# A change to a kernel

A Trainium2 kernel in Tile. Each change is traced through the code before it is run; then its result is given, and at the end why.

## The inputs

From the reference program:

~~~python
D_MODEL = 1024
BATCH = 1
SEQ = 512
DEPTH = 2
HGRN_WIDTH = D_MODEL // 2
HGRN_HEAD_DIM = 128
HGRN_HEADS = HGRN_WIDTH // HGRN_HEAD_DIM
HGRN_CHUNK = 64
HGRN_PROJ = 4 * HGRN_WIDTH
RWKV_WIDTH = D_MODEL // 2
RWKV_HEAD_DIM = 64
RWKV_HEADS = RWKV_WIDTH // RWKV_HEAD_DIM
RWKV_DECAY_LORA = 64
RWKV_AAA_LORA = 64
RWKV_GATE_LORA = 128
RWKV_LN_EPS = 64e-5
RWKV_PROJ = 3 * RWKV_WIDTH + RWKV_DECAY_LORA + RWKV_AAA_LORA + RWKV_GATE_LORA
AR_PROJ = HGRN_PROJ + RWKV_PROJ
ATTN_HEADS = 8
ATTN_HEAD_DIM = D_MODEL // ATTN_HEADS
MOBA_BLOCK = 256
MOBA_TOPK = 3
MOBA_QCHUNK = 64
ROPE_THETA = 10000.0
D_FF = 4 * D_MODEL
PLE_DIM = 256
N_EVEN = (DEPTH + 1) // 2
N_ODD = DEPTH // 2
NORM_EPS = 1e-6
kernel_name = 'hybrid_hgrn2_rwkv7_moba_trunk'
_drawn_inputs = setup_inputs
def setup_inputs(seed: int = 0) -> dict:
    key = jax.random.key(seed)
    ks = iter(jax.random.split(key, 40))
    def normal(shape, scale):
        return jax.random.normal(next(ks), shape, jnp.float32) * scale
    def gain(shape):
        return 1.0 + normal(shape, 0.05)
    D = D_MODEL
    mix_w = HGRN_WIDTH + RWKV_WIDTH
    return {
        'x': normal((BATCH, SEQ, D), 1.0),
        'p': normal((DEPTH, BATCH, SEQ, PLE_DIM), 1.0),
        'attn_norm': gain((DEPTH, D)),
        'mlp_norm': gain((DEPTH, D)),
        'w_in_ar': normal((N_EVEN, D, AR_PROJ), D ** -0.5),
        'w_out_ar': normal((N_EVEN, mix_w, D), mix_w ** -0.5),
        'hgrn_lb': normal((DEPTH + 1, HGRN_WIDTH), 0.5),
        'hgrn_onorm': gain((N_EVEN, HGRN_WIDTH)),
        'rwkv_mu': jax.random.uniform(next(ks), (N_EVEN, RWKV_PROJ), jnp.float32),
        'rwkv_w0': jax.random.uniform(next(ks), (N_EVEN, RWKV_WIDTH), jnp.float32, -3.0, 1.0),
        'rwkv_w2': normal((N_EVEN, RWKV_DECAY_LORA, RWKV_WIDTH), 0.1 * RWKV_DECAY_LORA ** -0.5),
        'rwkv_a0': normal((N_EVEN, RWKV_WIDTH), 0.5),
        'rwkv_a2': normal((N_EVEN, RWKV_AAA_LORA, RWKV_WIDTH), 0.1 * RWKV_AAA_LORA ** -0.5),
        'rwkv_g2': normal((N_EVEN, RWKV_GATE_LORA, RWKV_WIDTH), RWKV_GATE_LORA ** -0.5),
        'rwkv_kk': 0.85 + normal((N_EVEN, RWKV_WIDTH), 0.05),
        'rwkv_ka': 1.0 + normal((N_EVEN, RWKV_WIDTH), 0.05),
        'rwkv_rk': normal((N_EVEN, RWKV_WIDTH), 0.1),
        'rwkv_ln_w': gain((N_EVEN, RWKV_WIDTH)),
        'rwkv_ln_b': normal((N_EVEN, RWKV_WIDTH), 0.02),
        'w_qkv': normal((N_ODD, D, 3 * D), D ** -0.5),
        'w_o_attn': normal((N_ODD, D, D), D ** -0.5),
        'q_norm': gain((N_ODD, ATTN_HEAD_DIM)),
        'k_norm': gain((N_ODD, ATTN_HEAD_DIM)),
        'w_up': normal((DEPTH, D, D_FF), D ** -0.5),
        'w_down': normal((DEPTH, D_FF, D), D_FF ** -0.5),
        'ple_proj': normal((DEPTH, PLE_DIM, D), PLE_DIM ** -0.5),
        'ple_norm': gain((DEPTH, D)),
        'ple_gate': normal((DEPTH, D, D), D ** -0.5),
    }
def setup_inputs(seed=0):
    import zlib
    import numpy as np
    out = dict(_drawn_inputs(seed))
    spreads = {}
    factors = {'hgrn_lb': 3.842,
     'hgrn_onorm': 2.952,
     'rwkv_w2': 8.0,
     'rwkv_a2': 4.176,
     'rwkv_kk': 8.0,
     'rwkv_ka': 3.068,
     'rwkv_ln_w': 3.198,
     'rwkv_ln_b': 7.805,
     'q_norm': 8.0,
     'k_norm': 8.0,
     'ple_norm': 2.725}
    for name, (base, spread) in spreads.items():
        noise = np.random.default_rng([zlib.crc32(name.encode()), seed]).standard_normal(out[name].shape)
        drawn = base * np.exp(spread * noise) if base else spread * noise
        out[name] = jnp.asarray(drawn.astype(out[name].dtype))
    for name, factor in factors.items():
        out[name] = (out[name] * factor).astype(out[name].dtype)
    return out
~~~

## The kernel

This version passes the check below. Parts that the changes do not touch are left out, as marked.

~~~python
import math
from contextlib import ExitStack
import numpy as np
import concourse.bass as bass
import concourse.tile as tile
from concourse import mybir
from concourse._compat import with_exitstack
F32 = mybir.dt.float32
F32R = mybir.dt.float32r
F16 = mybir.dt.float16
BF16 = mybir.dt.bfloat16
I32 = mybir.dt.int32
U8 = mybir.dt.uint8
AF = mybir.ActivationFunctionType
OP = mybir.AluOpType
# ... lines 16 to 23 stand in the diff
NJ = S // P
KAPPA = math.exp(-0.5)
EPS = 1e-6
# ... lines 27 to 29 left out
VEC = {}
# ... lines 31 to 45 left out
def host_constants():
    c = np.zeros((P, NCST), np.float32)
    def put(name, a):
        o, n = CST[name]
        c[:, o:o + n] = a.reshape(P, n)
    i = np.arange(P)
    s, t = i[:, None], i[None, :]
    same = (s // 64) == (t // 64)
# ... lines 54 to 74 left out
W_ORDER = ([("in", c) for c in range(N_IN)] + [("ple0", c) for c in range(2)] + [("out", c) for c in range(8)]
           + [("mlp0", c) for c in range(64)] + [("gate0", c) for c in range(8)]
# ... lines 77 to 82 stand in the diff
    seq = [("u", 0)]
    for g in range(1, NG):
        seq += [("u", g), ("d", g - 1)]
    return seq + [("d", NG - 1)]
def host_weights(inp):
    def tiles(w):
        k, n = w.shape
        c = WU * P // k
        return w.reshape(k // P, P, n // c, c).transpose(2, 1, 0, 3).reshape(n // c, P, WU)
    out = np.empty((NW, P, WU), np.float32)
    def put(name, blocks):
# ... lines 94 to 104 stand in the diff
        order += [hp, 8 + hp, 16 + hp]
    put("qkv", [qkv[c] for c in order])
    put("o", tiles(inp["w_o_attn"][0]))
# ... lines 108 to 117 left out
def host_vectors(inp):
    v = np.zeros((P, NVEC), np.float32)
    def put(name, a):
        o, n = VEC[name]
        v[:, o:o + n] = a.reshape(n, P).T
# ... lines 123 to 138 left out
@with_exitstack
def trunk(ctx, tc, wts, xT, pT, vecs, lora, cst, rope, out, upto="all", dbg=None, mode=None):
# ... lines 141 to 155 stand in the diff
        o, _ = VEC[name]
        return (vec if t is None else t)[:, o + i:o + i + 1]
# ... lines 158 to 160 left out
    ident = cc("ident")
    vech = const.tile([P, NVEC], F32, name="vech")
    V.tensor_scalar(vech, vec, 0.5, None, op0=OP.mult)
    ones = const.tile([P, 1], F32, name="ones")
    V.memset(ones, 1.0)
    id16 = const.tile([P, P], F16, name="id16")
    V.tensor_copy(id16, ident)
# ... lines 168 to 199 stand in the diff
        a = small.tile([P, n], F32, name=f"ra_{tag}")
        V.tensor_scalar(a.bitcast(I32), m.bitcast(I32), 1, None, op0=OP.logical_shift_right)
        V.tensor_scalar(y.bitcast(I32), a.bitcast(I32), -1.0, MAGIC, op0=OP.mult, op1=OP.add)
        for _ in range(3):
            V.tensor_mul(a, y, y)
            V.scalar_tensor_tensor(a, a, -0.5, m, op0=OP.mult, op1=OP.mult)
# ... lines 206 to 213 stand in the diff
        else:
            A.activation(h, src, AF.Copy, scale=scale)
            V.scalar_tensor_tensor(l, src, scale, h.bitcast(F32), op0=OP.mult, op1=OP.subtract)
        return h, l
    class Stats:
        def __init__(self, n, cols=1, width=512):
            self.n, self.cols, self.i = n, cols, 0
            self.ps = pst.tile([P, 512], F32, name="pst")
        def add(self, sq, rhs):
            for j in range(NJ):
                T.matmul(self.ps[:, j * self.cols:(j + 1) * self.cols], sq[:, j * P:(j + 1) * P], rhs,
                         start=(self.i == 0 and j == 0), stop=(self.i == self.n - 1),
                         skip_group_check=True)
            self.i += 1
        def rs(self, scale, eps, tag, floor=None):
            c = NJ * self.cols
            m = small.tile([P, c], F32, name=f"m_{tag}")
            if floor is None:
                V.tensor_scalar(m, self.ps[:, :c], scale, eps, op0=OP.mult, op1=OP.add)
# ... lines 233 to 238 stand in the diff
            full = nrm.tile([P, S], F32, name="bc")
            V.tensor_copy(full.rearrange("p (c w) -> p c w", w=P // cols),
                          rt[:, :, None].to_broadcast([P, NJ * cols, P // cols]))
        for j in range(NJ):
            lhs = full[:, j * P:(j + 1) * P] if cols > 1 else rt[:, j:j + 1].to_broadcast([P, P])
# ... lines 244 to 255 stand in the diff
        def E(name="e", bufs=EB, shape=None, dt=F32):
            return ex.tile(shape or [P, S], dt, name=name, bufs=bufs)
        def Hh():
# ... lines 259 to 268 stand in the diff
            nc.scalar.dma_start(t, cst[:, CST[nm][0]:CST[nm][0] + S])
            t16 = mp.tile([P, S], BF16, name=nm)
            G.tensor_copy(t16, t)
# ... lines 272 to 292 left out
        c1 = mp.tile([P, 4], F32, name="c1")
        V.tensor_scalar(c1, lb, 0.5, 0.5, op0=OP.mult, op1=OP.add)
        c2 = mp.tile([P, 4], F32, name="c2")
# ... lines 296 to 314 stand in the diff
        lwa = mp.tile([P, S], F32, name="lwa")
        sg = mp.tile([P, S], F32, name="sg")
        def lora_evac(i, ps):
            r = mixed(12 + i, ps, "e")
            if i == 0:
                A.activation(lwa[:64], r[:64], AF.Tanh)
                V.tensor_copy(lwa[64:], r[64:])
            else:
                th = E()
                A.activation(th, r, AF.Tanh, scale=0.5)
                G.tensor_scalar(sg, th, 0.5, 0.5, op0=OP.mult, op1=OP.add)
        AZ = mp.tile([P, 2, 2, 2, P], F32, name="AZ")
        BZ = mp.tile([P, 2, 2, 2, P], F32, name="BZ")
# ... lines 328 to 331 left out
        hs = [slice(0, 64), slice(64, 128)]
        def c8(t):
            return t.rearrange("p (c t) -> p c t", t=64)
# ... lines 335 to 341 stand in the diff
        o_b = {}
# ... lines 343 to 349 stand in the diff
            G.tensor_scalar(th, th, 0.5, 0.5, op0=OP.mult, op1=OP.add)
            c = E()
            V.tensor_tensor_scan(c, s64, th, 0.0, op0=OP.mult, op1=OP.add)
            pd = E("pd", 1, [P, 8, 65])
            G.memset(pd[:, :, 0:1], 1.0)
# ... lines 355 to 361 stand in the diff
            kk = E()
            A.activation(kk, k, AF.Copy, scale=vcol("kk", hp))
            sq = E()
            A.activation(sq, kk, AF.Square)
# ... lines 366 to 379 stand in the diff
            G.tensor_scalar(ta, ta, -0.5, -0.5, op0=OP.mult, op1=OP.add)
            G.tensor_mul(ta, ta, kk)
            bh = ta
            V.tensor_mul(bh, bh, pi)
            al = E()
# ... lines 385 to 420 stand in the diff
                V.copy_predicated(XT, m8[:, 0, None, :].to_broadcast([P, 4, P]), n16)
                A.copy(X, four(lambda i: XT[:, i, :], lambda i: id16))
                for l in range(1, 6):
                    pp = E("pp", 1, [P, 4, P], F16)
                    A.copy(pp, four(lambda i: n16[:, i, :], lambda i: X[:, i, :]))
                    ps1 = four(lambda i: XT[:, i, :], lambda i: pp[:, i, :])
# ... lines 427 to 451 stand in the diff
                MU = E("MU", 1, [P, 2, 2, P])
                A.copy(MU.rearrange("p a x (h f) -> p a h x f", h=2),
# ... lines 454 to 460 stand in the diff
                        T.matmul(o, BZ[:, a, 0, c_, :], MU[:, a, 1, :], start=True, stop=False)
                        T.matmul(o, BZ[:, a, 1, c_, :], TOK[a][:, 1, :], start=False, stop=True)
                    pv = ps.rearrange("p (x c f) -> p x c f", x=2, c=2)
                    for h in range(2):
                        V.tensor_tensor(GB[hs[h], 2 * a:2 * a + 2, hs[h]], pv[hs[h], 0, :, hs[h]],
                                        cc("istack")[hs[h], None, :].to_broadcast([64, 2, 64]), op=OP.add)
                        for c_ in range(2):
# ... lines 468 to 484 stand in the diff
                    if c_ == 0:
# ... lines 486 to 497 stand in the diff
                    T.matmul(ps[:, c_ * 64:c_ * 64 + 64], SB[:, ch, :], rh_[:, ch * 64:ch * 64 + 64], start=True, stop=True)
# ... lines 499 to 505 stand in the diff
            sq = E()
            A.activation(sq, yc, AF.Square)
# ... lines 508 to 540 stand in the diff
            V.tensor_scalar(ff, ff, TINY, None, op0=OP.max)
            A.activation(ff, ff, AF.Ln)
# ... lines 543 to 556 stand in the diff
                d = Hh()
                G.tensor_tensor(w(d), w(b), w(b)[:, :, H - 1:H].to_broadcast([P, n, 2 * H]), op=OP.subtract)
                A.activation(w(d)[:, :, H:], w(d)[:, :, H:], AF.Exp)
# ... lines 560 to 566 stand in the diff
                V.copy_predicated(at, m8[:, l, None, :].to_broadcast([P, NJ, P]), j4(ps))
            d = Hh()
            G.tensor_tensor(j4(d), j4(b), j4(b)[:, :, P - 1:P].to_broadcast([P, NJ, P]), op=OP.subtract)
            A.activation(d, d, AF.Exp, scale=-1.0)
            G.tensor_mul(d, d, k)
            A.activation(b, b, AF.Exp)
# ... lines 573 to 584 stand in the diff
            V.tensor_copy(st_[:, :P], ps[:, :P])
# ... lines 586 to 685 stand in the diff
        rt, rb = norm_finish(st, "n")
        hs, pos, xs = {}, 0, []
        ph = ExitStack()
        hid = ph.enter_context(tc.tile_pool(name="hid", bufs=20))
        def up(g):
            nonlocal pos
            for c in range(4):
                def evac(m, ps):
                    r = tmp.tile([P, S], F32, name="r")
                    V.scalar_tensor_tensor(r, ps, 0.0, rb, op0=OP.max, op1=OP.mult)
                    A.activation(r, r, AF.Square)
                    hs[g, c] = split(hid, r, "hid")
                gemm(wnext(f"mlp{l}", pos), xg, evac)
                pos += 1
        def down(g):
            nonlocal pos
            for c in range(4):
                def evac(m, ps):
# ... lines 704 to 710 stand in the diff
            (up if kind == "u" else down)(g)
# ... lines 712 to 718 stand in the diff
                A.activation(t, ps, AF.Tanh, scale=0.5)
# ... lines 720 to 726 stand in the diff
        return st, xg
    def attention(st, xg):
        ph = ExitStack()
        ap = ph.enter_context(tc.tile_pool(name="ap", bufs=1))
        ax = ph.enter_context(tc.tile_pool(name="ax", bufs=2))
        rt, rb = norm_finish(st, "n")
# ... lines 733 to 735 left out
        for nm in ("qn", "kn"):
            tab[nm] = ap.tile([P, 2, S], F32, name=f"t{nm}")
# ... lines 738 to 742 left out
        res = {}
# ... lines 744 to 752 left out
        def qk_evac(ps, nm):
            u = ax.tile([P, S], F32, name="u", bufs=3)
            V.tensor_mul(u, ps, rb)
            sq = ax.tile([P, S], F32, name="sq", bufs=1)
            A.activation(sq, u, AF.Square)
            s2 = Stats(1)
            s2.add(sq, ones)
            r = s2.rs(1.0 / P, EPS, nm)
            if nm == "qn":
# ... lines 762 to 775 stand in the diff
                V.reduce_max(mx, ps[:, :n], axis=AX.X)
                V.tensor_scalar(mx, mx, sc[:, i:i + 1], -1.0, op0=OP.mult, op1=OP.mult)
                pt = ax.tile([P, n], F32, name=f"pt{i}")
# ... lines 779 to 781 left out
                G.tensor_scalar(pt, pt, sm, None, op0=OP.mult)
                pts.append(pt)
# ... lines 784 to 799 stand in the diff
                t["q"], t["sc"] = qk_evac(ps, "qn")
            def evk(m, ps):
                t["k"] = qk_evac(ps, "kn")
# ... lines 803 to 809 stand in the diff
                A.copy(t["v"], pt.rearrange("p (j t) -> p j t", t=P))
            for n, ev in enumerate((evq, evk, evv)):
                gemm(wnext("qkv", 3 * h + n), xg, ev)
# ... lines 813 to 827 stand in the diff
    c, rope = host_constants()
    v, lora = host_vectors(inp)
# ... lines 830 to 835 left out
def kernel(**inputs):
# ... lines 837 to 840 left out
    for name, a in host_arrays(inputs).items():
        arrays[f"in_{name}_dram"] = a
        args.append(nc.dram_tensor(f"in_{name}_dram", a.shape, mybir.dt.from_np(a.dtype), kind="ExternalInput").ap())
    args.append(nc.dram_tensor("out_0_dram", OUT_SHAPE, F32, kind="ExternalOutput").ap())
# ... lines 845 to 849 left out
~~~

## The check

Each version is built for the chip and then run in the instruction-level simulator with its race detector on. The run must end, and the outputs must be finite and agree with the reference within bounds. A version can fail by a data race, a semaphore race, a deadlock, NaN or inf, wrong values, a read of memory that it has not written, or a refusal by the build. The simulator fills memory that was never written with NaN and refuses most reads of bytes that still belong to an earlier tile. Tile gives a tile its slot at its first write; tiles of one tag take their slots in the order in which the code first writes them, while other ready work may be reordered; a deadlock over slots is found when the kernel is built.

## Change 1, to the kernel above

~~~diff
--- before.py
+++ after.py
@@ -16,8 +16,9 @@
 AX = mybir.AxisListType
 PSUM = bass.MemoryType.PSUM
 WU = 1024
-EB = 8
-HB = 6
+EB = 9
+HB = 8
+OFS = 3000
 P = 128
 S = 512
 D = 1024
@@ -77,6 +78,8 @@
            + [("qkv", c) for c in range(N_QKV)] + [("ple1", c) for c in range(2)] + [("o", c) for c in range(8)]
            + [("mlp1", c) for c in range(64)] + [("gate1", c) for c in range(8)])
 NW = len(W_ORDER)
+WI = {(nm, h): 4 * g + h for g, nm in enumerate("qfigrkv") for h in range(4)}
+WI["l", 0], WI["l", 1] = 28, 29
 W_INDEX = {n: i for i, n in enumerate(W_ORDER)}
 NG = 8
 def mlp_order():
@@ -94,11 +97,10 @@
         for c, b in enumerate(blocks):
             out[W_INDEX[(name, c)]] = b
     win = tiles(inp["w_in_ar"][0])
-    order = [28, 29]
-    for h in range(4):
-        order += [16 + h, 20 + h, 24 + h, 4 + h, h, 8 + h, 12 + h]
-    put("in", [win[c] for c in order])
-    put("out", tiles(inp["w_out_ar"][0]))
+    put("in", win)
+    qkv = tiles(inp["w_qkv"][0])
+    wo = inp["w_out_ar"][0].reshape(2, 4, P, D)
+    put("out", [b for h in range(4) for b in tiles(wo[:, h].reshape(2 * P, D))])
     qkv = tiles(inp["w_qkv"][0])
     order = []
     for hp in range(8):
@@ -141,15 +143,18 @@
     nc = tc.nc
     V, A, G, T = nc.vector, nc.scalar, nc.gpsimd, nc.tensor
     const = ctx.enter_context(tc.tile_pool(name="const", bufs=1))
-    wraw = ctx.enter_context(tc.tile_pool(name="wraw", bufs=2))
-    wsp = ctx.enter_context(tc.tile_pool(name="wsp", bufs=3))
     small = ctx.enter_context(tc.tile_pool(name="small", bufs=4))
     nrm = ctx.enter_context(tc.tile_pool(name="nrm", bufs=1))
-    pj = ctx.enter_context(tc.tile_pool(name="pj", bufs=3, space=PSUM))
+    pj = ctx.enter_context(tc.tile_pool(name="pj", bufs=2, space=PSUM))
     pst = ctx.enter_context(tc.tile_pool(name="pst", bufs=1, space=PSUM))
-    pm = ctx.enter_context(tc.tile_pool(name="pm", bufs=4, space=PSUM))
+    pmh = ctx.enter_context(tc.tile_pool(name="pmh", bufs=2, space=PSUM))
+    pmr = ctx.enter_context(tc.tile_pool(name="pmr", bufs=3, space=PSUM))
+    xp = ctx.enter_context(tc.tile_pool(name="xp", bufs=1))
+    x = [xp.tile([P, S], F32, name=f"x{k}") for k in range(8)]
     vec = const.tile([P, NVEC], F32, name="vec")
     nc.scalar.dma_start(vec, vecs)
+    for k in range(8):
+        (nc.sync if k % 2 else nc.scalar).dma_start(x[k], xT[:, k, :])
     cs = const.tile([P, NKEEP], F32, name="cs")
     nc.scalar.dma_start(cs, cst[:, :NKEEP])
     def vcol(name, i=0, t=None):
@@ -168,32 +173,35 @@
     def dump(name, t):
         if dbg is not None and name in dbg:
             nc.sync.dma_start(dbg[name], t)
-    wpos = [0]
+    W = {}
     def wnext(name, c):
         i = W_INDEX[(name, c)]
-        assert i == wpos[0], (name, c, i, wpos)
-        wpos[0] += 1
-        raw = wraw.tile([P, WU], F32, name="wr")
-        nc.sync.dma_start(raw, wts[i])
-        hi = wsp.tile([P, WU], F32R, name="whi")
-        lo = wsp.tile([P, WU], F32R, name="wlo")
-        A.copy(hi, raw)
-        V.tensor_sub(lo, raw, hi.bitcast(F32))
-        return hi, lo
+        parts = []
+        n = W["parts"]
+        u = WU // n
+        for z in range(n):
+            raw = W["raw"].tile([P, u], F32, name="wr")
+            nc.sync.dma_start(raw, wts[i, :, z * u:z * u + u])
+            hi = W["split"].tile([P, u], F32R, name="whi")
+            lo = W["split"].tile([P, u], F32R, name="wlo")
+            A.copy(hi, raw)
+            V.tensor_sub(lo, raw, hi.bitcast(F32))
+            parts.append((hi, lo))
+        return parts
     def mm3(ps, wh, wl, xh, xl, first, last):
         T.matmul(ps, wh, xh, start=first, stop=False)
         T.matmul(ps, wh, xl, start=False, stop=False)
         T.matmul(ps, wl, xh, start=False, stop=last)
-    def gemm(w, acts, evac, nk=8, korder=None):
-        hi, lo = w
+    def gemm(w, acts, evac, nk=8):
         width = WU // nk
         ntile = width // P
-        korder = korder or list(range(nk))
+        per = nk // len(w)
         for m in range(ntile):
             ps = pj.tile([P, S], F32, name="pj")
-            for n, k in enumerate(korder):
-                sl = slice(k * width + m * P, k * width + m * P + P)
-                mm3(ps, hi[:, sl], lo[:, sl], acts[k][0], acts[k][1], n == 0, n == nk - 1)
+            for k in range(nk):
+                hi, lo = w[k // per]
+                o = (k % per) * width + m * P
+                mm3(ps, hi[:, o:o + P], lo[:, o:o + P], acts[k][0], acts[k][1], k == 0, k == nk - 1)
             evac(m, ps)
     def rsqrt(m, n, tag):
         y = small.tile([P, n], F32, name=f"rs_{tag}")
@@ -206,8 +214,9 @@
             V.scalar_tensor_tensor(y, a, 1.5, y, op0=OP.add, op1=OP.mult)
         return y
     def split(pool, src, tag, scale=None):
-        h = pool.tile([P, S], F32R, name=f"{tag}")
-        l = pool.tile([P, S], F32R, name=f"{tag}")
+        kw = {"bufs": 4} if tag == "os" else {}
+        h = pool.tile([P, S], F32R, name=tag, **kw)
+        l = pool.tile([P, S], F32R, name=tag, **kw)
         if scale is None:
             A.copy(h, src)
             V.tensor_sub(l, src, h.bitcast(F32))
@@ -233,6 +242,23 @@
             else:
                 V.tensor_scalar(m, self.ps[:, :c], floor, None, op0=OP.max)
             return rsqrt(m, c, tag)
+    class NormAcc:
+        def __init__(self, ring):
+            self.ring, self.t = ring, None
+        def add(self, src, eng="act"):
+            sq = nrm.tile([P, S], F32, name="acc") if self.t is None else self.ring()
+            if eng == "act":
+                A.activation(sq, src, AF.Square)
+            else:
+                V.tensor_mul(sq, src, src)
+            if self.t is None:
+                self.t = sq
+            else:
+                G.tensor_add(self.t, self.t, sq)
+        def rs(self, tag):
+            st = Stats(1)
+            st.add(self.t, ones)
+            return st.rs(1.0 / D, EPS, tag)
     def bcast_rows(rt, cols, pool, tag):
         ps = pool.tile([P, S], F32, name=tag)
         if cols > 1:
@@ -244,12 +270,12 @@
             T.matmul(ps[:, j * P:(j + 1) * P], lhs, ident, start=True, stop=True)
         return ps
     def norm_finish(st, tag):
-        rt = st.rs(1.0 / D, EPS, tag)
+        rt = st.rs(tag)
         ps = bcast_rows(rt, 1, pj, "pj")
         rb = nrm.tile([P, S], F32, name="rb")
         A.copy(rb, ps)
         return rt, rb
-    def layer0_mixer(actp, op):
+    def layer0_mixer(actp):
         ph = ExitStack()
         mp = ph.enter_context(tc.tile_pool(name="mp", bufs=1))
         ex = ph.enter_context(tc.tile_pool(name="ex", bufs=2))
@@ -259,10 +285,12 @@
             return ex.tile([P, S], F32, name="h", bufs=HB)
         m8 = mp.tile([P, 13, P], U8, name="m8")
         lo_, n_ = CST["lev"]
-        for i in range(13):
-            t = E("hw", 2, [P, P])
-            nc.scalar.dma_start(t, cst[:, lo_ + i * P:lo_ + i * P + P])
-            G.tensor_copy(m8[:, i, :], t)
+        m8f = m8.rearrange("p l t -> p (l t)")
+        for i in range(0, 13 * P, S):
+            n = min(S, 13 * P - i)
+            t = E()
+            nc.scalar.dma_start(t[:, :n], cst[:, lo_ + i:lo_ + i + n])
+            G.tensor_copy(m8f[:, i:i + n], t[:, :n])
         sm = []
         for nm in ("s64", "s128"):
             t = E()
@@ -296,19 +324,15 @@
         V.tensor_scalar(c2, lb, -0.5, 0.5, op0=OP.mult, op1=OP.add)
         marks = cc("ar").rearrange("p (x t) -> p x t", x=2)
         xs = []
-        st = Stats(8)
+        st = NormAcc(E)
         for k in range(8):
-            xt = E()
-            nc.sync.dma_start(xt, xT[:, k, :])
-            xs.append(split(actp, xt, "act", vcol("an0", k)))
-            sq = Hh()
-            A.activation(sq, xt, AF.Square)
-            st.add(sq, ones)
+            xs.append(split(actp, x[k], "act", vcol("an0", k)))
+            st.add(x[k], "act" if k % 2 else "dve")
         rt, rb = norm_finish(st, "n")
         def mixed(mi, ps, name):
             u = E()
             V.tensor_mul(u, ps, rb)
-            r = E(name, 2 if name == "v" else 1) if name != "e" else E()
+            r = E(name, 2) if name != "e" else E()
             A.activation(r, u, AF.Copy, scale=vcol("mu", mi, vecm))
             V.scalar_tensor_tensor(r[:, 1:], u[:, :S - 1], vcol("mu", mi), r[:, 1:], op0=OP.mult, op1=OP.add)
             return r
@@ -335,7 +359,7 @@
         def j4(t):
             return t.rearrange("p (j t) -> p j t", t=P)
         def four(lhs, rhs):
-            ps = pm.tile([P, S], F32, name="pm")
+            ps = pmr.tile([P, S], F32, name="pmr")
             for i in range(4):
                 T.matmul(ps[:, i * P:i * P + P], lhs(i), rhs(i), start=True, stop=True)
             return ps.rearrange("p (i t) -> p i t", i=4)
@@ -343,7 +367,7 @@
         def rwkv(hp, r, k, v):
             lw = E("lw", 1, [P, 3, P])
             nc.scalar.dma_start(lw, lora[:, :, hp * P:hp * P + P])
-            ps = pm.tile([P, S], F32, name="pm")
+            ps = pmr.tile([P, S], F32, name="pmr")
             T.matmul(ps, lw[:, 0, :], lwa, start=True, stop=True)
             th = E()
             A.activation(th, ps, AF.Tanh, bias=vcol("w0", hp, vech), scale=0.5)
@@ -355,7 +379,7 @@
             A.activation(pd[:, :, 1:], c8(c), AF.Exp, scale=-KAPPA)
             A.activation(c, c, AF.Exp, scale=KAPPA)
             pi = c
-            ps = pm.tile([P, S], F32, name="pm")
+            ps = pmr.tile([P, S], F32, name="pmr")
             T.matmul(ps, lw[:, 1, :], lwa, start=True, stop=True)
             ta = E()
             A.activation(ta, ps, AF.Tanh, bias=vcol("a0", hp, vech), scale=0.5)
@@ -366,14 +390,14 @@
             st = Stats(1, 2)
             st.add(sq, cc("hsel"))
             rk = st.rs(None, None, "kk", floor=1e-24)
-            ps = bcast_rows(rk, 2, pm, "pm")
+            ps = bcast_rows(rk, 2, pmr, "pmr")
             V.tensor_mul(kk, kk, ps)
             kh = E()
             G.tensor_scalar(kh, ta, vcol("ka", hp, vech), vcol("ka", hp, vhm), op0=OP.mult, op1=OP.add)
             G.tensor_mul(kh, kh, k)
             bo = E("bo", 1)
             V.scalar_tensor_tensor(bo, r, vcol("rk", hp), kh, op0=OP.mult, op1=OP.mult)
-            ps = pm.tile([P, S], F32, name="pm")
+            ps = pmr.tile([P, S], F32, name="pmr")
             T.matmul(ps, cc("bones"), bo, start=True, stop=True)
             V.tensor_mul(bo, v, ps)
             V.tensor_mul(kh, kh, pi)
@@ -385,36 +409,42 @@
             G.tensor_tensor(c8(al), c8(kk), pd[:, :, 0:64], op=OP.mult)
             y = E("y", 1)
             rh_ = E("rh", 1)
+            G.tensor_tensor(c8(rh_), c8(r), pd[:, :, 1:65], op=OP.mult)
             mb = marks[:, None, :, :].to_broadcast([P, 2, 2, P])
             for g in range(2):
                 gs = slice(g * 256, g * 256 + 256)
                 for h in range(2):
                     A.copy(AZ[hs[h], :, h, 0, :], j4(al[hs[h], gs]))
-                    V.tensor_tensor(AZ[hs[h], :, h, 1, :].rearrange("p j (c t) -> p j c t", t=64),
-                                    r[hs[h], gs].rearrange("p (j c t) -> p j c t", c=2, t=64),
-                                    pd[hs[h], 4 * g:4 * g + 4, 1:65].rearrange("p (j c) t -> p j c t", c=2), op=OP.mult)
+                    A.copy(AZ[hs[h], :, h, 1, :], j4(rh_[hs[h], gs]))
                 NA, KA, TOK = [], [], []
                 for a in range(2):
                     j = 2 * g + a
                     js = slice(j * P, j * P + P)
                     for lst, src, nm in ((NA, bh, "NA"), (KA, kh, "KA")):
-                        ps = pm.tile([P, S], F32, name="pm")
+                        ps = pmr.tile([P, S], F32, name="pmr")
                         T.matmul(ps, src[:, js], AZ[:, a].rearrange("p h x t -> p (h x t)"), start=True, stop=True)
-                        t = E(nm, 3, [P, 2, 2, P])
+                        t = E(nm, 4 if nm == "NA" else 3, [P, 2, 2, P])
                         V.tensor_tensor(t, ps.rearrange("p (h x t) -> p h x t", h=2, x=2), mb, op=OP.mult)
                         lst.append(t)
-                    ps = pm.tile([P, S], F32, name="pm")
-                    for n, src in enumerate((al, v, bh, kh)):
+                    ps = pmr.tile([P, S], F32, name="pmr")
+                    for n, src in enumerate((al, v)):
                         T.transpose(ps[:, n * P:n * P + P], src[:, js], ident)
-                    t = E("TOK", 3, [P, 3, P])
+                    t = E("TOK", 4, [P, 3, P])
                     A.copy(t[:, 0:2, :], ps[:, :256].rearrange("p (x f) -> p x f", x=2))
-                    for c_ in range(2):
-                        A.copy(BZ[hs[c_], a, :, c_, :], ps[hs[c_], 256:].rearrange("p (x f) -> p x f", x=2))
                     TOK.append(t)
                 pk = [(a, h) for a in range(2) for h in range(2)]
+                ps = pmr.tile([P, S], F32, name="pmr")
+                for i, (a, h) in enumerate(pk):
+                    T.matmul(ps[:, i * 64:i * 64 + 64], KA[a][:, h, 0, :], TOK[a][:, 1, hs[h]], start=True, stop=True)
+                for a in range(2):
+                    A.copy(TOK[a][:, 2, :], ps[:, a * P:a * P + P])
+                ps = pmr.tile([P, S], F32, name="pmr")
+                for i, (a, h) in enumerate(pk):
+                    T.matmul(ps[hs[h], a * P:a * P + P], TOK[a][:, 1, hs[h]], KA[a][:, h, 1, :], start=True, stop=True)
+                A.copy(y[:, gs], ps[:, :256])
                 n16 = E("n16", 1, [P, 4, P], F16)
                 for a in range(2):
-                    G.tensor_copy(n16[:, 2 * a:2 * a + 2, :], NA[a][:, :, 0, :])
+                    A.copy(n16[:, 2 * a:2 * a + 2, :], NA[a][:, :, 0, :])
                 X = E("X", 1, [P, 4, P], F16)
                 XT = E("XT", 1, [P, 4, P], F16)
                 V.tensor_copy(XT, id16[:, None, :].to_broadcast([P, 4, P]))
@@ -427,25 +457,20 @@
                     ps2 = four(lambda i: pp[:, i, :], lambda i: XT[:, i, :])
                     V.copy_predicated(X, m8[:, 7 + l, None, :].to_broadcast([P, 4, P]), ps1)
                     V.copy_predicated(XT, m8[:, l, None, :].to_broadcast([P, 4, P]), ps2)
-                tt = E("tt", 1, [P, 4, P])
-                G.tensor_copy(tt, X)
-                ps = pm.tile([P, S], F32, name="pm")
+                tt = E("tt", 2, [P, 4, P])
+                A.copy(tt, X)
+                ps = pmr.tile([P, S], F32, name="pmr")
                 for i, (a, h) in enumerate(pk):
                     T.matmul(ps[:, i * P:i * P + P], NA[a][:, h, 0, :], tt[:, i, :], start=True, stop=False)
                     T.matmul(ps[:, i * P:i * P + P], id16, id16, start=False, stop=True)
-                er = E("er", 1, [P, 4, P], F16)
+                er = E("pp", 1, [P, 4, P], F16)
                 V.tensor_sub(er, ps.rearrange("p (i t) -> p i t", i=4), tt)
-                ps = pm.tile([P, S], F32, name="pm")
+                ps = pmr.tile([P, S], F32, name="pmr")
                 for i in range(4):
                     T.matmul(ps[:, i * P:i * P + P], er[:, i, :], XT[:, i, :], start=True, stop=False)
                     T.matmul(ps[:, i * P:i * P + P], id16, XT[:, i, :], start=False, stop=True)
                 A.copy(tt, ps.rearrange("p (i t) -> p i t", i=4))
-                ps = pm.tile([P, S], F32, name="pm")
-                for i, (a, h) in enumerate(pk):
-                    T.matmul(ps[:, i * 64:i * 64 + 64], KA[a][:, h, 0, :], TOK[a][:, 1, hs[h]], start=True, stop=True)
-                for a in range(2):
-                    A.copy(TOK[a][:, 2, :], ps[:, a * P:a * P + P])
-                ps = pm.tile([P, S], F32, name="pm")
+                ps = pmr.tile([P, S], F32, name="pmr")
                 for i, (a, h) in enumerate(pk):
                     T.matmul(ps[:, i * P:i * P + P].rearrange("p (x f) -> p x f", x=2), tt[:, i, :],
                              TOK[a][:, 0::2, hs[h]], start=True, stop=True)
@@ -454,7 +479,13 @@
                        ps.rearrange("p (a h x f) -> p a h x f", a=2, h=2, x=2))
                 HS = E("HS", 1, [P, 4, 64])
                 for a in range(2):
-                    ps = pm.tile([P, S], F32, name="pm")
+                    j = 2 * g + a
+                    ps = pmr.tile([P, S], F32, name="pmr")
+                    for n, src in enumerate((bh, kh)):
+                        T.transpose(ps[:, n * P:n * P + P], src[:, j * P:j * P + P], ident)
+                    for c_ in range(2):
+                        A.copy(BZ[hs[c_], a, :, c_, :], ps[hs[c_], :256].rearrange("p (x f) -> p x f", x=2))
+                    ps = pmr.tile([P, S], F32, name="pmr")
                     T.matmul(ps[:, :256], MU[:, a, 0, :], BZ[:, a, 0].rearrange("p c f -> p (c f)"), start=True, stop=True)
                     for c_ in range(2):
                         o = ps[:, 256 + c_ * P:256 + c_ * P + P]
@@ -468,17 +499,15 @@
                             ch = 4 * g + 2 * a + c_
                             V.tensor_scalar(HS[hs[h], 2 * a + c_, :], pv[hs[h], 1, c_, hs[h]],
                                             pd[hs[h], ch, 64:65], None, op0=OP.mult)
-                ps = pm.tile([P, S], F32, name="pm")
+                ps = pmr.tile([P, S], F32, name="pmr")
                 for i, (a, h) in enumerate(pk):
                     T.matmul(ps[hs[h], a * P:a * P + P], MU[:, a, 0, hs[h]], NA[a][:, h, 1, :], start=True, stop=True)
-                for h in range(2):
-                    V.tensor_tensor(j4(rh_[hs[h], gs]), j4(ps[hs[h], :256]), AZ[hs[h], :, h, 1, :], op=OP.add)
-                ps = pm.tile([P, S], F32, name="pm")
+                V.tensor_add(rh_[:, gs], rh_[:, gs], ps[:, :256])
+                ps = pmr.tile([P, S], F32, name="pmr")
                 for i, (a, h) in enumerate(pk):
                     o = ps[hs[h], a * P:a * P + P]
-                    T.matmul(o, MU[:, a, 1, hs[h]], NA[a][:, h, 1, :], start=True, stop=False)
-                    T.matmul(o, TOK[a][:, 1, hs[h]], KA[a][:, h, 1, :], start=False, stop=True)
-                A.copy(y[:, gs], ps[:, :256])
+                    T.matmul(o, MU[:, a, 1, hs[h]], NA[a][:, h, 1, :], start=True, stop=True)
+                V.tensor_add(y[:, gs], y[:, gs], ps[:, :256])
                 for c_ in range(4 * g, 4 * g + 4):
                     if c_ == 7:
                         continue
@@ -486,12 +515,12 @@
                         for h in range(2):
                             V.tensor_copy(SB[hs[h], 1, hs[h]], HS[hs[h], 0, :])
                         continue
-                    ps = pm.tile([P, S], F32, name="pm")
+                    ps = pmr.tile([P, S], F32, name="pmr")
                     T.matmul(ps[:, :P], GB[:, c_ - 4 * g, :], SB[:, c_, :], start=True, stop=True)
                     for h in range(2):
                         V.scalar_tensor_tensor(SB[hs[h], c_ + 1, hs[h]], ps[hs[h], hs[h]], pd[hs[h], c_, 64:65],
                                                HS[hs[h], c_ - 4 * g, :], op0=OP.mult, op1=OP.add)
-                ps = pm.tile([P, S], F32, name="pm")
+                ps = pmr.tile([P, S], F32, name="pmr")
                 f = 1 if g == 0 else 0
                 for c_ in range(f, 4):
                     ch = 4 * g + c_
@@ -499,7 +528,7 @@
                 yg = y[:, g * 256 + f * 64:g * 256 + 256]
                 V.tensor_add(yg, yg, ps[:, f * 64:256])
             dump(f"y{hp}", y)
-            ps = pm.tile([P, S], F32, name="pm")
+            ps = pmr.tile([P, S], F32, name="pmr")
             T.matmul(ps, cc("cmat"), y, start=True, stop=True)
             yc = E()
             A.copy(yc, ps)
@@ -508,33 +537,30 @@
             st = Stats(1, 2)
             st.add(sq, cc("hsel"))
             rl = st.rs(1.0 / 64, LN_EPS, "ln")
-            ps = bcast_rows(rl, 2, pm, "pm")
+            ps = bcast_rows(rl, 2, pmr, "pmr")
             V.tensor_mul(yc, yc, ps)
             G.tensor_scalar(yc, yc, vcol("lnw", hp), vcol("lnb", hp), op0=OP.mult, op1=OP.add)
             G.tensor_add(yc, yc, bo)
-            ps = pm.tile([P, S], F32, name="pm")
+            ps = pmr.tile([P, S], F32, name="pmr")
             T.matmul(ps, lw[:, 2, :], sg, start=True, stop=True)
-            ob = op.tile([P, S], F32, name=f"ob{hp}")
+            ob = E()
             V.tensor_mul(ob, yc, ps)
             dump(f"ob{hp}", ob)
-            o_b[hp] = ob
-        KS = [mp.tile([P, S], F32, name=f"KS{i}") for i in range(2)]
-        QS = [mp.tile([P, S], F32, name=f"QS{i}") for i in range(2)]
+            o_b[hp] = split(ex, ob, "os")
+        KS = [mp.tile([P, S], F32, name=f"KS{i}") for i in range(1)]
+        QS = [mp.tile([P, S], F32, name=f"QS{i}") for i in range(1)]
         for t in KS + QS:
             G.memset(t, 0.0)
         o_a = {}
-        def hgrn(h, q, ff, iv, g):
+        def hgrn(h, q, ff, iv, gproj):
             vt = E("vt", 1, [P, NJ, P])
-            ps = pm.tile([P, S], F32, name="pm")
+            ps = pmh.tile([P, S], F32, name="pmh")
             for j in range(NJ):
                 T.transpose(ps[:, j * P:j * P + P], iv[:, j * P:j * P + P], ident)
             A.copy(vt, j4(ps))
             th = Hh()
             A.activation(th, q, AF.Tanh)
             V.scalar_tensor_tensor(q, th, 1.0, q, op0=OP.add, op1=OP.mult)
-            th = Hh()
-            A.activation(th, g, AF.Tanh)
-            V.scalar_tensor_tensor(g, th, 1.0, g, op0=OP.add, op1=OP.mult)
             V.tensor_scalar(ff, ff, c2[:, h:h + 1], c1[:, h:h + 1], op0=OP.mult, op1=OP.add)
             k = Hh()
             G.tensor_scalar(k, ff, -1.0, 1.0, op0=OP.mult, op1=OP.add)
@@ -543,14 +569,14 @@
             b = Hh()
             V.tensor_tensor_scan(b, s128, ff, 0.0, op0=OP.mult, op1=OP.add)
             at = E("at", 1, [P, NJ, P])
-            ps = pm.tile([P, S], F32, name="pm")
+            ps = pmh.tile([P, S], F32, name="pmh")
             for j in range(NJ):
                 js = slice(j * P, j * P + P)
                 T.matmul(ps[:, js], k[:, js], q[:, js], start=True, stop=True)
             V.tensor_tensor(at, j4(ps), ident[:, None, :].to_broadcast([P, NJ, P]), op=OP.mult)
             for l in range(7):
                 H = 1 << l
-                ks, qs = KS[l % 2], QS[l % 2]
+                ks, qs = KS[0], QS[0]
                 n = S // (2 * H)
                 def w(t):
                     return t.rearrange("p (n t) -> p n t", t=2 * H)
@@ -560,7 +586,7 @@
                 A.activation(w(d)[:, :, :H], w(d)[:, :, :H], AF.Exp, scale=-1.0)
                 V.tensor_tensor(w(qs)[:, :, H:], w(d)[:, :, H:], w(q)[:, :, H:], op=OP.mult)
                 V.tensor_tensor(w(ks)[:, :, :H], w(d)[:, :, :H], w(k)[:, :, :H], op=OP.mult)
-                ps = pm.tile([P, S], F32, name="pm")
+                ps = pmh.tile([P, S], F32, name="pmh")
                 for j in range(NJ):
                     js = slice(j * P, j * P + P)
                     T.matmul(ps[:, js], ks[:, js], qs[:, js], start=True, stop=True)
@@ -573,12 +599,12 @@
             eb = small.tile([P, NJ], F32, name="eb")
             V.tensor_copy(eb, b[:, P - 1::P])
             V.tensor_mul(q, b, q)
-            ps = pm.tile([P, S], F32, name="pm")
+            ps = pmh.tile([P, S], F32, name="pmh")
             for j in range(3):
                 T.transpose(ps[:, j * P:j * P + P], d[:, j * P:j * P + P], ident)
             kt = Hh()
             A.copy(kt[:, :3 * P], ps[:, :3 * P])
-            ps = pm.tile([P, S], F32, name="pm")
+            ps = pmh.tile([P, S], F32, name="pmh")
             for j in range(3):
                 T.matmul(ps[:, j * P:j * P + P], kt[:, j * P:j * P + P], vt[:, j, :], start=True, stop=True)
             st_ = Hh()
@@ -586,100 +612,115 @@
             for j in range(1, 3):
                 V.scalar_tensor_tensor(st_[:, j * P:j * P + P], st_[:, j * P - P:j * P], eb[:, j:j + 1],
                                        ps[:, j * P:j * P + P], op0=OP.mult, op1=OP.add)
-            ps = pm.tile([P, S], F32, name="pm")
+            ps = pmh.tile([P, S], F32, name="pmh")
             for j in range(NJ):
                 js = slice(j * P, j * P + P)
                 T.matmul(ps[:, js], vt[:, j, :], at[:, j, :], start=True, stop=(j == 0))
                 if j:
                     T.matmul(ps[:, js], st_[:, j * P - P:j * P], q[:, js], start=False, stop=True)
-            o = op.tile([P, S], F32, name=f"oa{h}")
+            o = Hh()
             A.copy(o, ps)
             sq = Hh()
             A.activation(sq, o, AF.Square)
             st = Stats(1)
             st.add(sq, ones)
             ro = st.rs(1.0 / P, EPS, "on")
-            ps = bcast_rows(ro, 1, pm, "pm")
+            ps = bcast_rows(ro, 1, pmh, "pmh")
             V.scalar_tensor_tensor(o, o, vcol("on", h), ps, op0=OP.mult, op1=OP.mult)
+            g = gproj()
+            th = Hh()
+            A.activation(th, g, AF.Tanh)
+            V.scalar_tensor_tensor(g, th, 1.0, g, op0=OP.add, op1=OP.mult)
             G.tensor_mul(o, o, g)
             dump(f"oa{h}", o)
-            o_a[h] = o
-        wc = [0]
-        def proj(evac):
-            gemm(wnext("in", wc[0]), xs, lambda m, ps: evac(ps))
-            wc[0] += 1
+            o_a[h] = split(ex, o, "os")
+        acc, xg = NormAcc(E), []
+        def proj(c, evac):
+            gemm(wnext("in", c), xs, lambda m, ps: evac(ps))
         for i in range(2):
-            proj(lambda ps: lora_evac(i, ps))
+            proj(WI["l", i], lambda ps: lora_evac(i, ps))
+        t = {}
+        def proj_rkv(h):
+            for n, nm in enumerate("rkv"):
+                def evac(ps):
+                    t[nm, h] = mixed(4 * n + h, ps, nm)
+                with tc.high_priority(offset=OFS):
+                    proj(WI[nm, h], evac)
+        def proj_h(nm, h):
+            def evac(ps):
+                u = Hh()
+                if nm == "i":
+                    V.tensor_mul(u, ps, rb)
+                else:
+                    V.scalar_tensor_tensor(u, ps, 0.5, rb, op0=OP.mult, op1=OP.mult)
+                if nm == "f":
+                    A.activation(u, u, AF.Tanh)
+                t[nm, h] = u
+            proj(WI[nm, h], evac)
+            return t[nm, h]
+        def out_piece(h):
+            for c in range(2):
+                def evac(m, ps):
+                    k = 4 * c + m
+                    V.tensor_add(x[k], x[k], ps)
+                    if h == 3:
+                        post(k, acc, actp, "act", vcol("mn0", k), xg)
+                gemm(wnext("out", 2 * h + c), [o_a[h], o_b[h]], evac, nk=2)
+        proj_rkv(0)
         for h in range(4):
-            t = {}
-            def ev_rkv(nm, n):
-                def evac(ps):
-                    t[nm] = mixed(4 * n + h, ps, nm)
-                return evac
-            def ev_h(nm):
-                def evac(ps):
-                    u = E("h" + nm, 1)
-                    if nm == "i":
-                        V.tensor_mul(u, ps, rb)
-                    else:
-                        V.scalar_tensor_tensor(u, ps, 0.5, rb, op0=OP.mult, op1=OP.mult)
-                    if nm == "f":
-                        A.activation(u, u, AF.Tanh)
-                    t["h" + nm] = u
-                return evac
-            for n, nm in enumerate("rkv"):
-                proj(ev_rkv(nm, n))
-            rwkv(h, t["r"], t["k"], t["v"])
-            for nm in "fqig":
-                proj(ev_h(nm))
-            hgrn(h, t["hq"], t["hf"], t["hi"], t["hg"])
+            with tc.high_priority(offset=OFS):
+                rwkv(h, t["r", h], t["k", h], t["v", h])
+            for nm in "fqi":
+                proj_h(nm, h)
+            if h < 3:
+                proj_rkv(h + 1)
+            hgrn(h, t["q", h], t["f", h], t["i", h], lambda: proj_h("g", h))
+            if h:
+                out_piece(h - 1)
+        out_piece(3)
         ph.close()
-        return [o_a[h] for h in range(4)] + [o_b[h] for h in range(4)]
-    def ple(l):
+        return acc, xg
+    def ple(l, plp):
         pl = [plp.tile([P, S], F32, name=f"ple{m}") for m in range(8)]
         ps_ = []
         for k in range(2):
             t = tmp.tile([P, S], F32, name="r")
             nc.scalar.dma_start(t, pT[l, :, k, :])
             ps_.append(split(act2, t, "act2"))
-        st = Stats(8)
+        st = NormAcc(lambda: tmp.tile([P, S], F32, name="xsq"))
         def evac(m, ps):
             A.copy(pl[m], ps)
-            sq = tmp.tile([P, S], F32, name="xsq")
-            A.activation(sq, pl[m], AF.Square)
-            st.add(sq, ones)
+            st.add(pl[m])
         for c in range(2):
             gemm(wnext(f"ple{l}", c), ps_, lambda m, ps: evac(4 * c + m, ps), nk=2)
-        rt = st.rs(1.0 / D, EPS, "n")
+        rt = st.rs("n")
         V.tensor_scalar(rt, rt, 0.5, None, op0=OP.mult)
         rb = bcast_rows(rt, 1, pj, "pj")
         for m in range(8):
             V.scalar_tensor_tensor(pl[m], pl[m], vcol(f"pn{l}", m), rb, op0=OP.mult, op1=OP.mult)
         return pl
     act = ctx.enter_context(tc.tile_pool(name="act", bufs=16))
-    opl = ctx.enter_context(tc.tile_pool(name="opl", bufs=1))
-    of = layer0_mixer(act, opl)
+    def post(m, st, pool, tag, scale, dst):
+        st.add(x[m])
+        dst.append(split(pool, x[m], tag, scale))
+    with ExitStack() as wph:
+        W["raw"] = wph.enter_context(tc.tile_pool(name="wraw0", bufs=3))
+        W["split"] = wph.enter_context(tc.tile_pool(name="wsp0", bufs=3))
+        W["parts"] = 2
+        st, xg = layer0_mixer(act)
     if upto == "mix0":
         return
+    W["parts"] = 1
+    W["raw"] = ctx.enter_context(tc.tile_pool(name="wraw", bufs=3))
+    W["split"] = ctx.enter_context(tc.tile_pool(name="wsp", bufs=4))
     act2 = ctx.enter_context(tc.tile_pool(name="act2", bufs=16))
     tmp = ctx.enter_context(tc.tile_pool(name="tmp", bufs=2))
-    plp = ctx.enter_context(tc.tile_pool(name="plp", bufs=1))
-    o = [split(act, t, "act") for t in of]
-    x = []
-    for k in range(8):
-        x.append(opl.tile([P, S], F32, name="oa%d" % k if k < 4 else "ob%d" % (k - 4)))
-        nc.scalar.dma_start(x[k], xT[:, k, :])
-    def post(m, st, pool, tag, scale, dst):
-        sq = tmp.tile([P, S], F32, name="xsq")
-        A.activation(sq, x[m], AF.Square)
-        st.add(sq, ones)
-        dst.append(split(pool, x[m], tag, scale))
     def proj_out(name, acts, l):
-        st, xg = Stats(8), []
+        st, xg = NormAcc(lambda: tmp.tile([P, S], F32, name="xsq")), []
         for c in range(8):
             def evac(m, ps):
                 V.tensor_add(x[c], x[c], ps)
-                post(c, st, act2, "act2", vcol(f"mn{l}", c), xg)
+                post(c, st, act, "act", vcol(f"mn{l}", c), xg)
             gemm(wnext(name, c), acts, evac)
         return st, xg
     def mlp(l, st, xg):
@@ -704,7 +745,7 @@
                     k = 2 * c + m
                     V.tensor_add(x[k], x[k], ps)
                     if g == NG - 1:
-                        xs.append(split(act, x[k], "act"))
+                        xs.append(split(act2, x[k], "act2"))
                 gemm(wnext(f"mlp{l}", pos), [hs[g, i] for i in range(4)], evac, nk=4)
                 pos += 1
         for kind, g in mlp_order():
@@ -712,7 +753,7 @@
         ph.close()
         return xs
     def gate(l, xs, pl):
-        st, xg = (Stats(8), []) if l == 0 else (None, None)
+        st, xg = (NormAcc(lambda: tmp.tile([P, S], F32, name="xsq")), []) if l == 0 else (None, None)
         for k in range(8):
             def evac(m, ps):
                 t = tmp.tile([P, S], F32, name="r")
@@ -720,7 +761,7 @@
                 V.scalar_tensor_tensor(t, t, 1.0, pl[k], op0=OP.add, op1=OP.mult)
                 V.tensor_add(x[k], x[k], t)
                 if l == 0:
-                    post(k, st, act2, "act2", vcol("an1", k), xg)
+                    post(k, st, act, "act", vcol("an1", k), xg)
                 else:
                     nc.sync.dma_start(out[:, k, :], x[k])
             gemm(wnext(f"gate{l}", k), xs, evac)
@@ -762,14 +803,14 @@
                 sc = small.tile([P, NJ], F32, name="sc")
                 V.tensor_scalar(sc, r, P ** -0.5, None, op0=OP.mult)
                 return rotate(u, nm), sc
-            pb = bcast_rows(r, 1, pm, "pm")
+            pb = bcast_rows(r, 1, pmr, "pmr")
             V.tensor_mul(u, u, pb)
             return rotate(u, nm)
         def head(h, q, sc, k, v):
             pts = []
             for i in range(NJ):
                 n = (i + 1) * P
-                ps = pm.tile([P, S], F32, name="pm")
+                ps = pmr.tile([P, S], F32, name="pmr")
                 T.matmul(ps[:, :n], q[:, i * P:n], k[:, :n], start=True, stop=False)
                 T.matmul(ps[:, i * P:n], idb, cb, start=False, stop=True)
                 mx = small.tile([P, 1], F32, name="mx")
@@ -784,16 +825,16 @@
             pv = []
             for j in range(NJ):
                 n = (NJ - j) * P
-                ps = pm.tile([P, S], F32, name="pm")
+                ps = pmr.tile([P, S], F32, name="pmr")
                 for i in range(j, NJ):
                     T.transpose(ps[:, (i - j) * P:(i - j + 1) * P], pts[i][:, j * P:j * P + P], ident)
                 t = ax.tile([P, n], F32, name=f"pv{j}")
                 A.copy(t, ps[:, :n])
                 pv.append(t)
-            ps = pm.tile([P, S], F32, name="pm")
+            ps = pmr.tile([P, S], F32, name="pmr")
             for j in range(NJ):
                 T.matmul(ps[:, j * P:], v[:, j, :], pv[j], start=j == 0, stop=j == NJ - 1)
-            res[h] = split(act, ps, "act")
+            res[h] = split(act2, ps, "act2")
         for h in range(8):
             t = {}
             def evq(m, ps):
@@ -803,7 +844,7 @@
             def evv(m, ps):
                 u = ax.tile([P, S], F32, name="u", bufs=3)
                 V.tensor_mul(u, ps, rb)
-                pt = pm.tile([P, S], F32, name="pm")
+                pt = pmr.tile([P, S], F32, name="pmr")
                 for j in range(NJ):
                     T.transpose(pt[:, j * P:j * P + P], u[:, j * P:j * P + P], ident)
                 t["v"] = ax.tile([P, NJ, P], F32, name="vt")
@@ -813,15 +854,16 @@
             head(h, t["q"], t["sc"], t["k"], t["v"])
         ph.close()
         return [res[h] for h in range(8)]
-    pl = ple(0)
-    st, xg = proj_out("out", o, 0)
-    xs = mlp(0, st, xg)
-    st, xg = gate(0, xs, pl)
+    with tc.tile_pool(name="plp", bufs=1) as plp:
+        pl = ple(0, plp)
+        xs = mlp(0, st, xg)
+        st, xg = gate(0, xs, pl)
     o = attention(st, xg)
-    pl = ple(1)
-    st, xg = proj_out("o", o, 1)
-    xs = mlp(1, st, xg)
-    gate(1, xs, pl)
+    with tc.tile_pool(name="plp", bufs=1) as plp:
+        pl = ple(1, plp)
+        st, xg = proj_out("o", o, 1)
+        xs = mlp(1, st, xg)
+        gate(1, xs, pl)
 OUT_SHAPE = (P, 8, S)
 def host_arrays(inputs):
     inp = {k: np.asarray(v) for k, v in inputs.items()}
~~~

### Trace

1. The diff, hunk by hunk.
- `EB` 8→9, `HB` 6→8, new `OFS`; `WI` maps a projection name to a weight index.
- Host: `in` in natural order; `out` regrouped into two `nk=2` blocks per head.
- Pools: `pj` 3→2 banks, `pm` split into `pmh` (2) and `pmr` (3); `xp` holds `x0..x7`, loaded once.
- `wnext` loads in `W["parts"]` pieces; `gemm` indexes `w[k // per]`.
- `split`: tag `os` gets 4 slots.
- New `NormAcc`: accumulator in `nrm`, tag `acc`; `Stats(1)` created only in `rs`.
- `m8` loaded in 512-column pieces through tag `e`; the layer-0 norm reads `x[k]`; tags `r`, `k`, `v` get 2 slots.
- `rwkv`: `rh_` written early, KA products moved up, BZ transposes moved down, `er` shares tag `pp`, `ob` split into `os`.
- `KS`/`QS` reduced to one pair; `hgrn` projects `g` late and splits `o` into `os`.
- Mixer loop reordered, `out_piece` added; it returns `acc, xg`.
- `ple`, `proj_out`, `gate` use `NormAcc`; `act` and `act2` swap roles; `plp` is scoped per layer; the call `proj_out("out", o, 0)` is removed.

2. PSUM and SBUF. Banks: 2+1+2+3 = 8, the full count per partition. Mixer phase in KiB per partition, leaving out `const`, `small` and the other `mp` tiles common to both versions: `xp` 16, `act` 32, `wraw0` 6, `wsp0` 12, `nrm` 6, `ex` about 98.6, one `KS`/`QS` pair 4, total 174.6. The same items before: `wraw` 8, `wsp` 24, `nrm` 4, `act` 32, `opl` 16, `ex` about 85.1, two pairs 8, total 177.1. The phase shrinks. The MLP phase is 16+6+32+12+32+32+8+16+40 = 194. The old mixer peak was 177.1 plus at least 15.6 of printed `mp` tiles (`m8`, `s64`, `s128`, `lwa`, `sg`, `AZ`, `BZ`), before `GB` and `SB`, whose shapes are left out. The two are of the same size, and the exact total cannot be formed. Attention drops `plp` (16) and gains 14.

3. Weight indices. Old order per head: `16 + h, 20 + h, 24 + h` for r, k, v, then `4 + h, h, 8 + h, 12 + h` for f, q, i, g. `"qfigrkv"` gives q 0, f 4, i 8, g 12, r 16, k 20, v 24, which agrees. With `parts` = 2, `nk` = 8: `per` = 4, width 128; k = 3 reads part 0 at 384, k = 4 part 1 at 0, k = 7 part 1 at 384..512. With `nk` = 2: `per` = 1, width 512, part 0 pairs with `o_a[h]` and part 1 with `o_b[h]`, as in `wo[:, h]`. All slices are in bounds.

4. `m8` loop: i = 0, 512, 1024, 1536 with n = 512, 512, 512, 128, which covers 1664 columns. Only `t[:, :n]` is read.

5. `rwkv` reorder. `rh_` is written whole before `A.copy(AZ[..., 1, :], j4(rh_[hs[h], gs]))`, and the later `tensor_add` changes only the `gs` half already copied. `y[:, gs]` is first written by `A.copy(y[:, gs], ps[:, :256])`; the four matmuls cover both partition halves of columns 0..255, each a single group with `start=True, stop=True`. `BZ[:, a]` is written just before its matmuls in the same trip. `er` takes tag `pp` after the last `pp` is read by `ps2`, so its one slot is free. KA needs 2 live tiles of 3.

6. One `KS`/`QS` pair. At level l only half of each block is rewritten; the other half holds earlier finite values, after the initial `memset`. The old code had the same leftovers from level l−2. The result enters `at` through `copy_predicated` with `m8[:, l]`; the mask values are left out. No unwritten byte is read.

7. Does tag `os` lock? `rwkv(0)` takes two slots and `hgrn(0)` the other two. `rwkv(1)` then needs two of these slots released, and their reader `out_piece(0)` is written after `hgrn(1)`. `out_piece(0)` needs `whi`/`wlo` and `pj` tiles that follow those of the `g` projection of head 1. That projection needs an `h` slot; only `o` of head 1 is stuck among 8. The stuck `ob` holds one `e` slot of 9. Each `pst` user of head 1 comes before the split in its own function and needs no `os` tile. So `out_piece(0)` runs and frees all four slots. Heads 2 and 3 repeat this, and `out_piece(3)` ends the chain without a cycle.

8. Tag `act`, 16 slots, all held by `xs`. The new tiles come from `post` in `out_piece(3)`. The last reader of `xs` is `proj_h("g", 3)`, which precedes it and needs no `act` slot. This closes.

9. Tag `acc`. The tile is `nrm.tile([P, S], F32, name="acc")` and `nrm` has `bufs=1`: one slot. Users in code order:
- acc A: layer-0 input norm, read by `norm_finish(st, "n")` in the mixer, then released.
- acc B: `acc = NormAcc(E)`, first written in `out_piece(3)` at k = 0, returned as `st`.
- acc C: `st = NormAcc(...)` inside `ple(0, plp)`, first written by `st.add(pl[m])` at m = 0.
The caller runs `pl = ple(0, plp)` and then `xs = mlp(0, st, xg)`. B's last reader is `st.add(self.t, ones)` in `rs`, reached from `norm_finish(st, "n")` at the head of `mlp(0)`. C therefore gets the slot only after matmuls that are written later in the code.

10. Can those later matmuls run ahead? They write `self.ps = pst.tile([P, 512], F32, name="pst")`, the first write of that tile. Tag `pst` in code order: the tile of `rt = st.rs("n")` in `ple(0)`, then the tile of `mlp(0)`. Tiles of one tag are first written in code order, so the `mlp` tile is written after the `ple` tile. The `ple` tile's first write is a matmul reading acc C. The chain is: C's first write needs B's release; B's release needs the `mlp` matmuls on `pst`; those follow the `ple` matmuls on `pst`; those need C written. This is a cycle over slots and does not depend on timing. `tc.high_priority` wraps only mixer code, and the Trainium skill does not say what it does.

11. Remaining `acc` users. The one of `gate(0)` is consumed at the head of `attention`, before `ple(1)`. In layer 1, `ple(1)` finishes `st.rs("n")` before `proj_out("o", ...)` opens its accumulator. In the old layer 0 the order was likewise `ple`, `proj_out`, `mlp`; moving the output projection into the mixer is what puts `ple(0)` inside B's lifetime.

12. Role swap. `mlp` reads `xg` from `act` and writes `xs` to `act2`; `ple` uses 4 `act2` tiles, released by its gemms. In layer 1, `res[h]` fills all 16 `act2` slots before `ple(1)` asks for 4, and `proj_out("o")` reads them later; the old code had `res` in `act`. The `o` weights follow the `ple1` weights in tags `whi`/`wlo`: 4 slots hold two `ple1` and two `o` blocks, but all eight `o` gemms must run, and their `pj` tiles follow those of `ple(1)`, which need the `act2` splits. This is a second slot cycle, later in the program.

13. Weighing. Space stays near the passing peak, so a refusal is possible but not shown. The cycle of steps 9 and 10 on `acc` and `pst` is certain on every schedule and comes first; the `act2`/`pj` cycle of step 12 stands behind it. Both are slot deadlocks, which the build finds before any value is computed. The forecast is a deadlock reported at build.

Verdict before the run: it deadlocks (chance of passing: 3 in 100).

### Result

The version deadlocked.

~~~text
DeadlockException: Deadlock detected!
Tile acc_5056 (needed by I-5057, InstActivation from kernel.py::251) is waiting for a slot of tag 'acc' (without tag= or offset=, a tile's tag is its name) of pool 'nrm' (bufs=1); all of that tag's slots are held by acc_4880.
Tile xsq_5088 (needed by I-5089, InstActivation from kernel.py::251) is waiting for a slot of tag 'xsq' (without tag= or offset=, a tile's tag is its name) of pool 'tmp' (bufs=2); all of that tag's slots are held by xsq_5066, xsq_5077.
Tile whi_5359 (needed by I-5361, InstTensorCopy from kernel.py::187) is waiting for a slot of tag 'whi' (without tag= or offset=, a tile's tag is its name) of pool 'wsp' (bufs=4); all of that tag's slots are held by whi_5207, whi_5245, whi_5283, whi_5321.
Tile wr_5471 (needed by I-5472, InstDMACopy from kernel.py::184) is waiting for a slot of tag 'wr' (without tag= or offset=, a tile's tag is its name) of pool 'wraw' (bufs=3); all of that tag's slots are held by wr_5357, wr_5395, wr_5433.
If the tiles on a line above must be live at the same time, raise bufs= for their tag or give some of them another tag.
  line 887, in kernel: with tile.TileContext(nc) as tc:
~~~

## Trying a fix

Steps 9 and 10 found this: acc_5056 is tile C of `ple(0)`, and acc_4880 is tile B, holding the one slot of tag 'acc'. Finishing B's norm before `ple(0)` releases it without more space. Step 12's `act2` cycle is mended too.

~~~diff
--- before.py
+++ after.py
@@ -687,5 +687,5 @@
             t = tmp.tile([P, S], F32, name="r")
             nc.scalar.dma_start(t, pT[l, :, k, :])
-            ps_.append(split(act2, t, "act2"))
+            ps_.append(split(act if l else act2, t, "act" if l else "act2"))
         st = NormAcc(lambda: tmp.tile([P, S], F32, name="xsq"))
         def evac(m, ps):
@@ -724,6 +724,5 @@
             gemm(wnext(name, c), acts, evac)
         return st, xg
-    def mlp(l, st, xg):
-        rt, rb = norm_finish(st, "n")
+    def mlp(l, rb, xg):
         hs, pos, xs = {}, 0, []
         ph = ExitStack()
@@ -856,6 +855,7 @@
         return [res[h] for h in range(8)]
     with tc.tile_pool(name="plp", bufs=1) as plp:
+        rt, rb = norm_finish(st, "n")
         pl = ple(0, plp)
-        xs = mlp(0, st, xg)
+        xs = mlp(0, rb, xg)
         st, xg = gate(0, xs, pl)
     o = attention(st, xg)
@@ -863,5 +863,6 @@
         pl = ple(1, plp)
         st, xg = proj_out("o", o, 1)
-        xs = mlp(1, st, xg)
+        rt, rb = norm_finish(st, "n")
+        xs = mlp(1, rb, xg)
         gate(1, xs, pl)
 OUT_SHAPE = (P, 8, S)
~~~

B is now read on `pst` before C is written, and `ple(0)` does not use tag `rb`, so that value can live into `mlp`. In layer 1 `ple` takes four `act` slots after attention's last projection has read `xg`; its own gemms free them before `proj_out` writes there. No pool grows. The remaining risk is a race or wrong value hidden behind the deadlock, since the scheduler never finished; the repair itself closes both printed cycles. Chance of passing: 76 in 100.

The patched version passed the check.

The run confirms that both edits together pass the check; the patched version was not run on a chip. The patch cures the fault: B's reader is now written before C's first write, and no pool grows. It gives up little: `rb` stays live across `ple(0)`. The message prints only the cycle on `acc`; the one on `act2` is the trace's own finding, so "both printed cycles" above claims one too many. A second `acc` slot would also break the `acc` cycle, for 2 KiB more per partition; that was not run. The `act2` edit was not tested alone, so its need is not proven by a run.

## Why change 1 failed

The check supplies the rule that tiles of one tag are first written in code order; a slot is free only after its holder's last use. A reader written after the waiting write can release the slot only if no other tag's order blocks it; here the order of `pst` did. The earlier kernel had no `acc` tag, and its `Stats(8)` of `ple` was finished before `proj_out` opened the next.

The same rule governs `act2`: when live tiles fill a tag, the last uses of enough of them must be able to run before the write that waits for a slot. Before the change, `res` was in `act` and `ple` in `act2`.

On a chip. The build stops while the instructions are being ordered, so no program exists and nothing reaches a chip.

The trace in hindsight. Steps 9 and 10 decided it: one `acc` slot, held across `ple(0)`, with the `pst` order closing the cycle.

The second cycle, of step 12, is absent from the patched version, where `ple(1)` splits into `act`; no run stopped on that cycle or tested its edit alone.

The patched version leaves every pool as it was and passes, which settles for this check the space doubt of step 2, tag `os` (step 7), tag `act` (step 8) and the single `KS`/`QS` pair (step 6). Step 2 rested on unprinted `const`, `GB` and `SB` shapes, step 6 on unprinted mask values.

To carry over. When a change makes a function return a live tile from a one-slot tag, or moves a phase earlier, list every user of that tag in code order and check that each tile's last reader is written before the next tile's first write, or can run ahead without needing the later tile, either through its data or through another tag's order. After swapping the roles of two pools, recount the live tiles at each remaining request.
